# A change to a kernel

A Trainium2 kernel in raw Bass. Each change is traced through the code before it is run; then its result is given, and at the end why.

## The inputs

From the reference program:

~~~python
D_MODEL = 2048
BATCH = 1
SEQ = 256
DEPTH = 1
ATTN_WIDTH = D_MODEL // 2
ATTN_HEAD_DIM = 128
N_ATTN_HEADS = ATTN_WIDTH // ATTN_HEAD_DIM
SSM_WIDTH = D_MODEL - ATTN_WIDTH
SSM_HEAD_DIM = 64
N_SSM_HEADS = SSM_WIDTH // SSM_HEAD_DIM
N_SSM_GROUPS = 2
SSM_HEADS_PER_GROUP = N_SSM_HEADS // N_SSM_GROUPS
D_STATE = 128
SSM_CONV = 4
SSM_CHUNK = 256
SSM_CONV_CH = SSM_WIDTH + 2 * N_SSM_GROUPS * D_STATE
MOBA_BLOCK = 256
MOBA_TOPK = 3
MOBA_Q_CHUNK = 32
REL_BUCKETS = 32
REL_MAX_DIST = 128
FFN_DIM = 5632
FFN_CONV = 3
IN_COLS = 3 * ATTN_WIDTH + 2 * SSM_WIDTH + 2 * N_SSM_GROUPS * D_STATE + N_SSM_HEADS
EPS = 1e-6
D_MIX = D_MODEL
D_RWKV = D_MIX // 2
RWKV_HEAD = 64
RWKV_HEADS = D_RWKV // RWKV_HEAD
D_POOL = D_MIX - D_RWKV
POOL_WINDOWS = (2, 4, 8, 16)
N_POOL_GROUPS = len(POOL_WINDOWS)
POOL_GROUP = D_POOL // N_POOL_GROUPS
DECAY_LORA = max(32, int(round(1.8 * D_RWKV ** 0.5 / 32)) * 32)
AAA_LORA = max(32, int(round(1.8 * D_RWKV ** 0.5 / 32)) * 32)
def setup_inputs(seed=0):
    out = dict(first_inputs(seed))
    for name, value in second_inputs(seed + 1).items():
        if name != "x":
            out[name + "_2"] = value
    return out
def setup_inputs(seed=0):
    import zlib
    import numpy as np
    out = dict(_drawn_inputs(seed))
    spreads = {}
    factors = {'b_ada': 3.378,
     'norm_mix_g': 2.854,
     'attn_norm_g': 4.889,
     'conv_ssm_b': 8.0,
     'd_skip': 21.514,
     'ssm_norm_g': 4.38,
     'norm_ffn_g': 3.214,
     'conv_ffn_b': 8.0,
     'b_ada_2': 3.534,
     'w2_2': 2.808,
     'a0_2': 5.474,
     'ln_x_w_2': 5.15,
     'ln_x_b_2': 33.223,
     'pool_b_2': 21.428,
     'conv_b_2': 8.0,
     'pool_scale_2': 3.737,
     'norm2_g_2': 3.203}
    for name, (base, spread) in spreads.items():
        noise = np.random.default_rng([zlib.crc32(name.encode()), seed]).standard_normal(out[name].shape)
        drawn = base * np.exp(spread * noise) if base else spread * noise
        out[name] = jnp.asarray(drawn.astype(out[name].dtype))
    for name, factor in factors.items():
        out[name] = (out[name] * factor).astype(out[name].dtype)
    return out
~~~

## The kernel

This version passes the check below. Parts that the changes do not touch are left out, as marked.

~~~python
from contextlib import ExitStack
import numpy as np
import concourse.bass as bass
from concourse import mybir
F32 = mybir.dt.float32
F32R = mybir.dt.float32r
ALU = mybir.AluOpType
ACT = mybir.ActivationFunctionType
AX_X = mybir.AxisListType.X
P = 128
D = 2048
T = 256
KT = D // P
# ... lines 14 to 30 left out
FFN_A, FFN_B = 12, 10
# ... lines 32 to 34 left out
IN1, OUT1, UP1A, UP1B = 2, 10, 14, 26
C_LORA, C_POOL, C_RKV, OUT2, UP2A, UP2B = 36, 38, 42, 54, 70, 82
# ... lines 37 to 41 left out
U_UP1A = U_OUT1 + 16
U_DN1A = U_UP1A + 4 * FFN_A
U_UP1B = U_DN1A + 2 * FFN_A
# ... lines 45 to 49 left out
U_UP2A = U_OUT2 + 16
U_DN2A = U_UP2A + 4 * FFN_A
U_UP2B = U_DN2A + 2 * FFN_A
# ... lines 53 to 61 left out
MODS = 6 * KT
# ... lines 63 to 114 left out
    def add(self, ins):
        ins.then_inc(self.sem, 1)
        self.k += 1
# ... lines 118 to 122 left out
def build_program(nc, a, out):
    with ExitStack() as ctx:
        def sem(name):
            return ctx.enter_context(nc.semaphore(name))
        def sb(stack, name, shape, dt=F32):
            return stack.enter_context(nc.sbuf_tensor(name, shape, dt))
        with ExitStack() as under:
            w_lo = sb(under, "w_lo", [P, 4, UNIT], F32R)
        w_raw = sb(ctx, "w_raw", [P, 4, UNIT])
        w_hi = sb(ctx, "w_hi", [P, 4, UNIT], F32R)
        ada_raw = sb(ctx, "ada_raw", [P, 2, D])
        ada_c = sb(ctx, "ada_c", [P, D])
        with ExitStack() as under:
            rk_a = sb(under, "rk_a", [P, 4, T])
# ... lines 137 to 142 stand in the diff
            kept_raw = sb(under, "kept_raw", [P, 2, UNIT])
        with ExitStack() as under:
            cs_b = sb(under, "cs_b", [P, SSM_HEADS, T])
        with ExitStack() as under:
            prob_t_b = sb(under, "prob_t_b", [P, 4, 384])
        h_hi = sb(ctx, "h_hi", [P, KT, T], F32R)
        with ExitStack() as under:
            kept_hi = sb(under, "kept_hi", [P, 2, UNIT], F32R)
        with ExitStack() as under:
            x_tok = sb(under, "x_tok", [P, 2, WIDTH])
        with ExitStack() as under:
            prob_t_a = sb(under, "prob_t", [P, 4, 384])
        h_lo = sb(ctx, "h_lo", [P, KT, T], F32R)
        par = sb(ctx, "par", [P, NPAR])
        mod = sb(ctx, "mod", [P, 2 * MODS])
        gain = sb(ctx, "gain", [P, KT])
        half_shift = sb(ctx, "half_shift", [P, 1])
        ident = sb(ctx, "ident", [P, P])
        ones = sb(ctx, "ones", [P, P])
        with ExitStack() as under:
            scan_m = sb(under, "scan_m", [P, T])
            lora_wa = sb(under, "lora_wa", [P, 2, P])
        rstd = sb(ctx, "rstd", [P, 2, T])
        with ExitStack() as under:
            prod = sb(under, "prod", [P, 2, T])
        tmp = sb(ctx, "tmp", [P, 4, T])
        ps = ctx.enter_context(nc.psum_tensor("ps", [P, 8, 512], F32))
        with ExitStack() as s:
            first_raw = sb(s, "first_raw", [P, 4, D])
        with ExitStack() as s:
            with ExitStack() as under:
                mix_sq = sb(under, "mix_sq", [P, 12, T])
                mix_sum = sb(under, "mix_sum", [P, T])
            hid_hi = sb(s, "hid_hi", [P, 2 * FFN_A, T], F32R)
            hid_lo = sb(s, "hid_lo", [P, 2 * FFN_A, T], F32R)
            conv_y = sb(s, "conv_y", [P, 2, 4, T])
            silu_g = sb(s, "silu_g", [P, 2, T])
        with ExitStack() as s:
            with ExitStack() as under:
                sb(under, "xbc_heads", [P, HT, T])
                bias_b = sb(under, "bias_b", [P, 4, T])
                logit_b = sb(under, "logit_b", [P, 4, 384])
# ... lines 185 to 191 left out
            with ExitStack() as t:
                bias = [sb(t, "bias", [P, 4, T]), bias_b]
# ... lines 194 to 244 left out
        act_evac, dve_evac = sem("act_evac"), sem("dve_evac")
# ... lines 246 to 266 left out
        def pc(name, j):
            return par[:, bass.ds(PCOL[name] + j, 1)]
        made = {}
        def S(name):
            if name not in made:
                made[name] = sem(name)
            return made[name]
# ... lines 274 to 276 left out
        N_H1, N_SSM, N_ATT, N_F1, N_H2, N_POOL, N_RWKV, N_F2 = 0, 16, 24, 32, 48, 64, 72, 80
# ... lines 278 to 285 left out
        def bank(b, a0=0, a1=T):
            return ps[:, b, a0:a1]
        def chunk_runs(eng, c0, c1, e0, body):
            n = (c1 - c0) // 2
            if n >= 2:
                with eng.Fori(0, n) as i:
                    body(i * 2 + c0, (e0 + c0) % 2)
                    body(i * 2 + (c0 + 1), (e0 + c0 + 1) % 2)
                c0 += 2 * n
            for c in range(c0, c1):
                body(c, (e0 + c) % 2)
        def down_order(e_next):
            first = 8 * (e_next % 2)
# ... lines 299 to 301 left out
        def _(sp):
# ... lines 303 to 352 left out
            for b in range(2):
# ... lines 354 to 358 left out
                sp.dma_start(bias[b][:], src).then_inc(bias_in[b], 16)
# ... lines 360 to 446 left out
        def wkv_pe(pe, mm, pair, i):
# ... lines 448 to 573 left out
            for s, g, b in both:
                pe.wait_ge(S("u"), of(i, 4, 3, s))
                for k, src, n in ((0, u_tok[s], 0), (1, tok[s][:, 2], 2)):
                    for t in range(2):
                        for h, p in enumerate(HALVES):
                            for e, rows in enumerate(HALVES):
                                last = mm(ps[rows, b + h, T + t * 64:T + t * 64 + 64], src[p, t, rows],
                                          mats[s][p, 2 * e + t, n, :], start=k == 0 and t == 0, stop=k == 1 and t == 1,
                                          skip_group_check=True)
# ... lines 583 to 603 left out
        def _(pe):
            mm = nc.tensor.matmul
            pe.nop().then_inc(units_used, 2)
            def stat(s, tiles=None, b=0, more=False):
                if s:
                    pe.wait_ge(var_ready, s)
                for k in tiles or range(STATS[s]):
                    q = sq_base[s] + k
                    pe.wait_ge(sq_ready, q + 1)
                    mm(bank(b), ones[:], tmp[:, q % 4], start=k == 0 and not more, stop=k == STATS[s] - 1).then_inc(sq_used, 1)
            def three(o, hi, lo, r_hi, r_lo, first, last, **kw):
# ... lines 615 to 620 stand in the diff
                    pe.wait_ge(dve_evac, c + (e0 + 1))
                    for i in range(i0, 4):
                        pe.wait_ge(lo_ready, 4 * c + (u0 + i + 1))
                        pe.wait_ge(n_lo, min(n0 + (16 if kind == "tile" else 4 * i + 4), n_all))
                        w_h, w_l = w_hi[:, slot_of(i, u0)], w_lo[:, slot_of(i, u0)]
                        if kind == "tile":
                            for k in range(KT):
# ... lines 628 to 640 stand in the diff
                                for j in range(4):
                                    w = slice(kk * 512 + j * P, kk * 512 + j * P + P)
                                    last = three(bank(4 * par_ + j), w_h[:, w], w_l[:, w], h_hi[:, k],
                                                 h_lo[:, k], k == 0, k == KT - 1)
                        else:
                            for kk in range(4):
                                k = 4 * i + kk
                                w = slice(kk * 512, kk * 512 + 512)
                                for j in range(2):
                                    o, t = ps[:, 4 * par_ + j, :], slice(j * P, j * P + P)
                                    mm(o, h_hi[:, k, t], w_h[:, w], start=k == 0, stop=False)
                                    mm(o, h_lo[:, k, t], w_h[:, w], start=False, stop=False)
                                    last = mm(o, h_hi[:, k, t], w_l[:, w], start=False, stop=k == KT - 1)
                        last.then_inc(units_used, 1)
                return body
            def down(u0, hc0, e_next, n, name=None):
                def body(b, first=False):
                    for i in range(2 if first else 0, 4):
                        pe.wait_ge(hid_lo_s, 2 * b + (hc0 + i // 2 + 1))
                        pe.wait_ge(lo_ready, 4 * b + (u0 + i + 1))
                        w_h, w_l = w_hi[:, slot_of(i, u0)], w_lo[:, slot_of(i, u0)]
                        for j in range(16):
                            w = slice(j * P, j * P + P)
                            o = ps[:, j // 2, (j % 2) * T:(j % 2) * T + T]
                            last = three(o, w_h[:, w], w_l[:, w], at(hid_hi, 4 * b + i),
                                         at(hid_lo, 4 * b + i), False, False, skip_group_check=True)
                        last.then_inc(units_used, 1)
                order = down_order(e_next)
                pe.wait_ge(hid_lo_s, hc0 + 1)
                for half in range(2):
                    pe.wait_ge(act_evac, e_next + 1 + half)
                    pe.wait_ge(dve_evac, e_next + 1 + half)
                    for i in range(2):
                        pe.wait_ge(lo_ready, u0 + i + 1)
                        w_h, w_l = w_hi[:, slot_of(i, u0)], w_lo[:, slot_of(i, u0)]
# ... lines 676 to 684 left out
                if name is not None:
                    b = n // 4 - 1
                    pe.wait_ge(hid_lo_s, 2 * b + hc0 + 2)
                    pe.wait_ge(lo_ready, 4 * b + u0 + 2)
                    pe.wait_ge(S(name + "_kept_lo"), 2)
                    for j in down_order(e_next):
                        w = slice(j * P, j * P + P)
                        for i in range(4):
                            w_h, w_l = ((w_hi[:, slot_of(i, u0)], w_lo[:, slot_of(i, u0)]) if i < 2 else
# ... lines 694 to 706 left out
            def opens(n):
                pe.wait_ge(act_evac, n + 1)
                pe.wait_ge(dve_evac, n + 1)
            def pair(u, n, k0, first, n0=None, ks=(0, 8)):
# ... lines 711 to 713 left out
                w_h, w_l = w_hi[:, u % 4], w_lo[:, u % 4]
# ... lines 715 to 723 left out
            def lora_tile(i):
                u = U_LORA + i
                pe.wait_ge(lo_ready, u + 1)
                w_h, w_l = w_hi[:, u % 4], w_lo[:, u % 4]
# ... lines 728 to 736 left out
            for k in range(KT):
                pe.wait_ge(n_lo, N_H1 + k + 1)
                pe.wait_ge(lo_ready, U_QK + k + 1)
                w_h, w_l = w_hi[:, k % 4], w_lo[:, k % 4]
# ... lines 741 to 748 left out
            pe.wait_ge(act_evac, OUT1 + 2)
            pe.wait_ge(dve_evac, OUT1 + 2)
# ... lines 751 to 794 left out
                    h, o = 4 * b + i, 4 - 4 * b + i
                    mm(ps[:, o, 0:T], v_tok[:, 0, h * P:h * P + P], prob_t[b][:, i, 0:T], start=True, stop=False)
                    last = mm(ps[:, o, P:T], v_tok[:, 1, h * P:h * P + P], prob_t[b][:, i, T:384], start=False, stop=True)
                last.then_inc(S("pv"), 1)
            pe.wait_ge(S("att_out"), 2)
            stat(3)
            chunk_runs(pe, 0, 4, OUT1, chunk(U_OUT1, OUT1, N_ATT, "cols", N_F1))
# ... lines 802 to 812 stand in the diff
            lora_tile(0)
            lora_tile(1)
            opens(C_LORA + 1)
            lora_tile(2)
            for j in range(4):
                for h in range(2):
# ... lines 819 to 834 left out
            pe.wait_ge(wkv_con_in, 32)
            pe.wait_ge(S("lora_act"), 3)
            for i in range(HT // 2):
                wkv_pe(pe, mm, pair, i)
            for j in range(8):
                pair(U_OUT2 + 8 + j, OUT2 + 8 + j, 0, True, None if j else N_RWKV)
# ... lines 841 to 851 stand in the diff
            both = groups(i)
            units = [u[0] for u in beside(i)]
            after = beside(i + 1)[0][0] if i < 3 else units[6]
            if i:
                hi_unit(units[1])
                evac(i, 2)
            for s, g, b in both:
                act.wait_ge(S("wk_free"), g + 1)
            for s, g, b in both:
                act.wait_ge(S("lora_mm"), g + 1)
                A(wk[s][:, 0], ps[:, b, 0:T], ACT.Sigmoid, bias=pcol("w0", g))
                A(wk[s][:, 2], ps[:, b + 1, 0:T], ACT.Sigmoid, bias=pcol("a0", g)).then_inc(S("gates"), 1)
            for s, g, b in both:
                act.wait_ge(S("kk"), g + 1)
                A(wtmp[s][:, 3], wk[s][:, 3], ACT.Square).then_inc(S("kk_sq"), 1)
            act.wait_ge(dve_evac, rkv_chunk(i, 2)[0] + 3)
            if i == 3:
                act.nop().then_inc(act_evac, 16)
            for s, g, b in both:
                nc.scalar.copy(ar[s][:, 0], rkv_tile(i, 2, s)).then_inc(S("vc"), 1)
            hi_unit(units[2])
            for s, g, b in both:
                act.wait_ge(S("v_turned"), g + 1)
                nc.scalar.copy(tok[s][:, 2], ps[:, b + 2, T:512].rearrange("p (b t) -> p b t", b=2)).then_inc(S("v_tok"), 1)
# ... lines 876 to 878 left out
            for s, g, b in both:
                act.wait_ge(S("kk_floor"), g + 1)
                A(wtmp[s][:, 3], wtmp[s][:, 3], ACT.Ln, scale=float(2 ** LN_SHIFT)).then_inc(S("kk_ln"), 1)
            for s, g, b in both:
                act.wait_ge(S("kk_ln"), g + 1)
                A(wtmp[s][:, 3], wtmp[s][:, 3], ACT.Exp, scale=-0.5, bias=half_shift[:, 0:1]).then_inc(S("kk_rsqrt"), 1)
            for s, g, b in both:
# ... lines 886 to 888 left out
                A(wtmp[s][:, 0], wtmp[s][:, 0], ACT.Exp, scale=-EXPM05).then_inc(S("decay_exps"), 1)
# ... lines 890 to 893 left out
            for m in range(5):
                for s, g, b in both:
                    act.wait_ge(S("half"), of(i, 5, m, s))
                    nc.scalar.copy(wtmp[s][:, 2], ps[:, b + 2, 0:T]).then_inc(S("yt"), 1)
# ... lines 898 to 904 left out
                if m == 2:
                    for s, g, b in both:
                        act.wait_ge(S("mv_mm"), g + 1)
                        nc.scalar.copy(wtmp[s][:, 1], ps[:, b, 0:T]).then_inc(S("mv"), 1)
            for q in range(4):
                p = slice(64 * (q % 2), 64 * (q % 2) + 64)
                for s, g, b in both:
                    act.wait_ge(S("u_mm"), of(i, 4, q, s))
                    nc.scalar.copy(u_tok[s][p, q // 2, :], ps[p, b, P:T]).then_inc(S("u"), 1)
            if i == 2:
                act.wait_ge(n_t, N_RWKV + 4)
                act.wait_ge(units_used, U_OUT2 + 2)
                nc.scalar.copy(h_hi[:, HT:KT], pool_raw[:]).then_inc(n_hi, 8)
            for s, g, b in both:
                act.wait_ge(S("y_mm"), g + 1)
                nc.scalar.copy(wk[s][:, 0], ps[:, b + 2, 0:T]).then_inc(S("y_states"), 1)
            for s, g, b in both:
                act.wait_ge(S("y_centred"), g + 1)
                A(wtmp[s][:, 0], wk[s][:, 0], ACT.Square).then_inc(S("y_sq"), 1)
            if i == 2:
                nc.scalar.copy(h_hi[:, 0:4], y_raw[:]).then_inc(n_hi, 4)
            for s, g, b in both:
                act.wait_ge(S("y_var"), g + 1)
                A(wtmp[s][:, 1], wtmp[s][:, 1], ACT.Ln).then_inc(S("y_ln"), 1)
            for s, g, b in both:
                act.wait_ge(S("y_ln"), g + 1)
                A(wtmp[s][:, 1], wtmp[s][:, 1], ACT.Exp, scale=-0.5).then_inc(S("y_rsqrt"), 1)
            if i >= 2:
                for s, g, b in both:
                    act.wait_ge(n_t, N_RWKV + g + 1)
                    nc.scalar.copy(h_hi[:, g], wtmp[s][:, 2]).then_inc(n_hi, 1)
        @block.scalar
        def _(act):
            A = nc.scalar.activation
            act.nop().then_inc(act_evac, 2)
            def hi(c, i, u0):
                if absent(c, i, u0):
                    return
                slot = slot_of(i, u0)
                act.wait_ge(w_loaded[slot], 16 * c + 16 * ((u0 + i) // 4 + 1))
                act.wait_ge(units_used, 4 * c + (u0 + i - 1))
                nc.scalar.copy(w_hi[:, slot], w_raw[:, slot]).then_inc(hi_ready, 1)
            def hi_unit(u):
# ... lines 948 to 950 left out
                nc.scalar.copy(w_hi[:, u % 4], w_raw[:, u % 4]).then_inc(hi_ready, 1)
            def chunk_done(c, u0):
                act.wait_ge(units_used, 4 * c + (u0 + 4 + 2))
            def stat(s, tiles, dst_free):
                act.wait_ge(n_lo, dst_free)
                for k, src in enumerate(tiles):
                    q = sq_base[s] + k
                    if q >= 4:
                        act.wait_ge(sq_used, q - 3)
                    A(tmp[:, q % 4], src, ACT.Square).then_inc(sq_ready, 1)
            def root(s):
                act.wait_ge(var_ready, s + 1)
                A(rstd[:, s % 2], rstd[:, s % 2], ACT.Sqrt).then_inc(root_ready, 1)
            def norm(n0, dst, shifts):
# ... lines 965 to 982 stand in the diff
                for f in evac:
                    f(c1 - 1, (e0 + c1 - 1) % 2)
                if not ahead:
                    hi(0, 1, u_next)
            def none(c, par_):
                pass
# ... lines 989 to 991 left out
            A(ada_c[:], ada_c[:], ACT.Silu).then_inc(c_ready, 1)
# ... lines 993 to 997 left out
            for k in range(KT):
                act.wait_ge(n_t, N_H1 + k + 1)
                A(h_hi[:, k], tmp[:, k % 4], ACT.Identity, bias=mod[:, SHIFT_M + k:SHIFT_M + k + 1]).then_inc(n_hi, 1)
# ... lines 1001 to 1003 left out
            for e in range(2):
                nc.scalar.copy(qk[:, 8 * e:8 * e + 4].rearrange("p (b a) t -> p b (a t)", b=2),
                               ps[:, 4 * e:4 * e + 2, :]).then_inc(act_evac, 1)
            def in1_evac(c, par_):
                chunk_done(c, U_IN1)
                if c == 0:
                    act.wait_ge(units_used, U_IN1 + 7)
                    act.nop().then_inc(act_evac, 1)
                elif c < 4:
# ... lines 1013 to 1016 left out
                    last.then_inc(act_evac, 1)
                elif c < 6:
                    j = 4 * (c - 4)
                    A(z_ssm[:, j:j + 4], ps[:, 4 * par_:4 * par_ + 4, 0:T], ACT.Silu).then_inc(act_evac, 1)
                else:
                    o = 512 * (c - 6)
                    nc.scalar.copy(v_tok[:, 0, o:o + 512], ps[:, 4 * par_, :]).then_inc(act_evac, 1)
            def in1_silu(c, par_):
                if 1 <= c < 4:
                    act.wait_ge(dve_evac, c + (IN1 + 3))
                    A(xbc[:, 4 * (c - 1):4 * c], xbc[:, 4 * (c - 1):4 * c], ACT.Silu).then_inc(S("xbc_silu"), 1)
            for c in range(1, 8):
# ... lines 1029 to 1034 left out
                if c == 3:
                    act.wait_ge(S("dt_in"), 1)
                    A(sp_w[:, 1], sp_w[:, 1], ACT.Exp).then_inc(S("dt_exp"), 1)
                    act.wait_ge(par_in, 16)
                    A(sp_w[:, 4, 0:1], pcol("a_log", rows=16), ACT.Exp).then_inc(S("dt_exp"), 1)
# ... lines 1040 to 1042 left out
            def decay_diff(h):
# ... lines 1044 to 1047 left out
                for t in range(2):
                    last = A(lm[:, h % 4, 256 * t:256 + 128 * t], cs_b[:, h, 128 * t:T], ACT.Relu,
                             bias=dt_tok[:, 2 + t, h:h + 1], scale=-1.0)
# ... lines 1051 to 1053 left out
            for h in range(SSM_HEADS):
# ... lines 1055 to 1057 left out
                A(lm[:, h % 4], lm[:, h % 4], ACT.Exp, scale=-1.0).then_inc(S("decay"), 1)
# ... lines 1059 to 1075 left out
            def turned(b):
                act.wait_ge(S("probs_turned"), b + 1)
                nc.scalar.copy(prob_t[b][:], ps[:, 4 - 4 * b:8 - 4 * b, 0:384]).then_inc(S("prob_t"), 1)
            def attended(b):
                act.wait_ge(S("pv"), b + 1)
                nc.scalar.copy(qk[:, 4 * b:4 * b + 4], ps[:, 4 - 4 * b:8 - 4 * b, 0:T]).then_inc(S("att_out"), 1)
# ... lines 1082 to 1088 left out
            norm(N_SSM, HT, zero[:4])
            turned(1)
            attended(0)
            norm(N_SSM + 4, HT + 4, zero[:4])
            attended(1)
            act.wait_ge(S("att_out"), 2)
            stat(3, [qk[:, k] for k in range(HT)], N_ATT)
# ... lines 1096 to 1115 stand in the diff
            def down(u0, n, u_next=None, name=None):
                hi(0, 2, u0)
                hi(0, 3, u0)
                with act.Fori(1, n // 4 - (name is not None)) as b:
                    for i in range(4):
                        hi(b, i, u0)
                if name is not None:
# ... lines 1123 to 1126 left out
                if u_next is not None:
                    hi(0, 0, u_next)
                    hi(0, 1, u_next)
            hi(0, 2, U_OUT1)
            hi(0, 3, U_OUT1)
            for c in range(1, 4):
                hi(c, 0, U_OUT1)
                hi(c, 1, U_OUT1)
                chunk_done(c - 1, U_OUT1)
                act.nop().then_inc(act_evac, 1)
                hi(c, 2, U_OUT1)
                hi(c, 3, U_OUT1)
            for k in (0, 4, 8):
                act.wait_ge(dve_evac, OUT1 + 3 + k // 4)
                A(mix_sq[:, k:k + 4], x[:, k:k + 4], ACT.Square).then_inc(S("mix_sq"), 1)
            hi(0, 0, U_UP1A)
            hi(0, 1, U_UP1A)
            chunk_done(3, U_OUT1)
            act.nop().then_inc(act_evac, 1)
            act.wait_ge(n_lo, N_F1)
            act.wait_ge(dve_evac, UP1A + 2)
            stat(4, xs[12:16], N_F1)
            root(4)
            norm(N_F1, 0, [mod[:, SHIFT_F + k:SHIFT_F + k + 1] for k in range(KT)])
# ... lines 1151 to 1170 stand in the diff
                f(11, (UP1A + 11) % 2)
            down(U_DN1A, 2 * FFN_A, U_UP1B)
            stream(U_UP1B, UP1B, 0, FFN_B, hidden(UP1B, U_UP1B, FFN_A, "fcw"), U_DN1B)
            down(U_DN1B, 2 * FFN_B, name="mid")
            def tile_squares(name, n, order):
                for k, j in enumerate(order):
                    if name == "mid" and k in (4, 10):
# ... lines 1178 to 1182 left out
                    last = A(dst[:, 0:T], x[:, j], ACT.Square)
                    if n == 2:
                        last = A(dst[:, T:2 * T], x[:, j], ACT.Square, scale=pcol("final_g", j))
# ... lines 1186 to 1191 left out
            def lora_evac(tiles, c):
# ... lines 1193 to 1196 left out
                last.then_inc(act_evac, 1)
            def pool_evac(j):
                g, c = 3 - j, C_POOL + j
                act.wait_ge(units_used, U_POOL + 2 * j + 4)
                nc.scalar.copy(u_pool[:, 2 * g:2 * g + 2].rearrange("p a t -> p (a t)"), ps[:, c % 2, :]).then_inc(act_evac, 1)
            def rkv_evac(i, n):
# ... lines 1203 to 1207 left out
                last.then_inc(act_evac, 1)
# ... lines 1209 to 1215 left out
            act.wait_ge(dve_evac, C_LORA + 4)
            A(wa_in[0:64, :], wa_in[0:64, :], ACT.Tanh).then_inc(S("lora_act"), 1)
            A(g_in[:, 0], g_in[:, 0], ACT.Sigmoid).then_inc(S("lora_act"), 1)
            A(g_in[0:32, 1], g_in[0:32, 1], ACT.Sigmoid).then_inc(S("lora_act"), 1)
# ... lines 1220 to 1234 left out
            for j in range(8):
                hi_unit(U_OUT2 + 10 + j)
                act.wait_ge(dve_evac, OUT2 + 8 + j + 3)
                for k in (2 * j, 2 * j + 1):
                    q = sq_base[7] + k
                    act.wait_ge(sq_used, q - 3)
                    A(tmp[:, q % 4], xs[k], ACT.Square).then_inc(sq_ready, 1)
# ... lines 1242 to 1249 left out
        def wkv_dve(dve, steps, lo_unit, evac, add_half, i):
            V = nc.vector
            stt, ts, tt = V.scalar_tensor_tensor, V.tensor_scalar, V.tensor_tensor
# ... lines 1253 to 1263 left out
            dve.wait_ge(dve_evac, rkv_chunk(i, 1)[0] + 3)
            for s, g, b in both:
                ts(KK[s], rkv_tile(i, 1, s), pcol("k_k", g), None, ALU.mult).then_inc(S("kk"), 1)
# ... lines 1267 to 1312 left out
            dve.wait_ge(dve_evac, rkv_chunk(i, 2)[0] + 3)
# ... lines 1314 to 1381 left out
            if i == 2:
                dve.wait_ge(n_hi, N_POOL + 8)
                tt(h_lo[:, HT:KT], pool_raw[:], h_hi[:, HT:KT].bitcast(F32), ALU.subtract).then_inc(n_lo, 8)
# ... lines 1385 to 1387 left out
            if i == 2:
                dve.wait_ge(n_hi, N_RWKV + 4)
                tt(h_lo[:, 0:4], y_raw[:], h_hi[:, 0:4].bitcast(F32), ALU.subtract).then_inc(n_lo, 4)
# ... lines 1391 to 1401 left out
            for s, g, b in both:
                dve.wait_ge(n_t, N_RWKV + g + 1)
                if i >= 2:
                    dve.wait_ge(n_hi, N_RWKV + g + 1)
                    tt(h_lo[:, g], wtmp[s][:, 2], h_hi[:, g].bitcast(F32), ALU.subtract).then_inc(n_lo, 1)
# ... lines 1407 to 1409 left out
        def _(dve):
            V = nc.vector
            stt, ts, tt = V.scalar_tensor_tensor, V.tensor_scalar, V.tensor_tensor
            steps = Steps(dve, dve_step)
            dve.nop().then_inc(dve_evac, 2)
            def lo(c, i, u0):
                if absent(c, i, u0):
                    return
                slot = slot_of(i, u0)
                dve.wait_ge(hi_ready, 4 * c + (u0 + i + 1))
                tt(w_lo[:, slot], w_raw[:, slot], w_hi[:, slot].bitcast(F32), ALU.subtract).then_inc(lo_ready, 1)
# ... lines 1421 to 1423 left out
            def chunk_done(c, u0):
                dve.wait_ge(units_used, 4 * c + (u0 + 4 + 2))
            def ada(pair, slot):
                dve.wait_ge(ada_loaded[slot], 8 * pair - 8 * slot - 8 * (ADA_FIRST - 2))
                ada_sum(pair, ada_raw[:, slot])
# ... lines 1429 to 1437 left out
            def var(s, width, b=0):
                dve.wait_ge(sq_used, sq_base[s + 1])
                ts(rstd[:, s % 2], bank(b), 1.0 / width, EPS, ALU.mult, ALU.add).then_inc(var_ready, 1)
            def inverse(s):
                dve.wait_ge(root_ready, s + 1)
                V.reciprocal(rstd[:, s % 2], rstd[:, s % 2]).then_inc(rstd_ready, 1)
                dve.wait_ge(rstd_ready, s + 1)
            def norm(n0, s, src, gains, shifts, dst):
                for k0 in range(0, len(src), 4):
# ... lines 1447 to 1450 left out
                    for k in range(k0, k0 + 4):
                        dve.wait_ge(n_hi, n0 + k + 1)
                        stt(out=h_lo[:, dst + k], in0=tmp[:, (n0 + k) % 4], scalar=shifts[k],
                            in1=h_hi[:, dst + k].bitcast(F32), op0=ALU.add, op1=ALU.subtract).then_inc(n_lo, 1)
            def gains_of(scale0, name):
                mod_bias(scale0 - KT, 2 * KT)
                steps.link(stt(out=gain[:], in0=mod[:, scale0:scale0 + KT], scalar=1.0, in1=pcol(name, 0, KT),
                               op0=ALU.add, op1=ALU.mult))
                return [gain[:, k:k + 1] for k in range(KT)]
            def finish(c, e0, evac, u_next, ahead=True):
                lo(0, 0, u_next)
                if ahead:
                    lo(0, 1, u_next)
                for f in evac:
                    f(c, (e0 + c) % 2)
                if not ahead:
                    lo(0, 1, u_next)
            def stream(u0, e0, c0, c1, evac, p0, pairs, u_next=None, ahead=True):
                def some_ada(c, i, odd):
                    for q in ada_after(pairs, i):
                        ada(pairs * c + (p0 - pairs * c0 + q), (p0 + q + pairs * (odd - c0)) % 2)
                for i in range(4):
# ... lines 1473 to 1478 stand in the diff
                    lo(c, 1, u0)
                    evac[0](c - 1, 1 - par_)
                    some_ada(c, 1, (par_ - e0) % 2)
                    lo(c, 2, u0)
                    evac[1](c - 1, 1 - par_)
                    some_ada(c, 2, (par_ - e0) % 2)
# ... lines 1485 to 1491 stand in the diff
                def body(c, par_):
                    for i in range(4):
# ... lines 1494 to 1499 stand in the diff
            xs = [x[:, k] for k in range(KT)]
            zero = [pcol("zero")] * KT
            dve.wait_ge(c_ready, 1)
            dve.wait_ge(par_in, 16)
            steps.link(ts(gain[:], pcol("b_ada", SCALE_M, KT), 1.0, None, ALU.add))
            for q in range(2 * AHEAD):
# ... lines 1506 to 1508 left out
            for k in range(KT):
# ... lines 1510 to 1513 left out
                m, g = slice(SHIFT_M + k, SHIFT_M + k + 1), slice(k, k + 1)
# ... lines 1515 to 1528 left out
            for e in range(2):
                V.tensor_copy(qk[:, 8 * e + 4:8 * e + 8].rearrange("p (b a) t -> p b (a t)", b=2),
                              ps[:, 4 * e + 2:4 * e + 4, :]).then_inc(dve_evac, 1)
            def in1_evac(c, par_):
# ... lines 1533 to 1537 left out
                elif c < 4:
                    dve.wait_ge(act_evac, c + (IN1 + 3))
                    for d in range(1, 4):
                        for i in range(4):
# ... lines 1542 to 1545 left out
                            if d == 3 and i == 3:
                                last.then_inc(dve_evac, 1)
# ... lines 1548 to 1551 left out
                elif c < 6:
                    dve.nop().then_inc(dve_evac, 1)
                else:
                    o = 512 * (c - 6)
                    V.tensor_copy(v_tok[:, 1, o:o + 512], ps[:, 4 * par_ + 1, :]).then_inc(dve_evac, 1)
# ... lines 1557 to 1585 left out
            for c in range(8):
                for i in range(4):
# ... lines 1588 to 1591 left out
                    if c == 1 and i == 2:
                        dve.wait_ge(units_used, U_IN1 + 7)
                        dve.nop().then_inc(dve_evac, 1)
# ... lines 1595 to 1669 left out
            norm(N_ATT, 3, [qk[:, k] for k in range(HT)], [pcol("attn_g", k) for k in range(HT)], zero, 0)
            def add_to_x(u0, gate0):
                def f(c, par_):
                    chunk_done(c, u0)
                    for i in range(4):
                        last = stt(out=at(x, 4 * c + i), in0=bank(4 * par_ + i), scalar=col(mod, 4 * c + (gate0 + i)),
                                   in1=at(x, 4 * c + i), op0=ALU.mult, op1=ALU.add)
# ... lines 1677 to 1694 stand in the diff
                def rest(c, par_):
# ... lines 1696 to 1702 stand in the diff
                    if k > 1:
                        dve.wait_ge(S(name + "_sum"), k - 1)
                    tt(square_sum(n), square_sum(n) if k > 1 else squares(0, n), squares(k, n), ALU.add).then_inc(S(name + "_sum"), 1)
                for k, j in enumerate(order):
                    if name == "mid" and k in (5, 11):
                        lo_unit(U_LORA + k // 11)
                    dve.wait_ge(S(name + "_tile"), k // 2 * 2 + 2)
                    stt(out=x[:, j], in0=ps[:, j // 2, (j % 2) * T:(j % 2) * T + T], scalar=mod[:, gate0 + j:gate0 + j + 1],
# ... lines 1711 to 1717 left out
            def down(u0, n, gate0, p0, pairs, e_next, done, u_next=None, name=None):
                def some_ada(b, i):
                    for q in ada_after(pairs, i):
                        ada(pairs * b + (p0 + q), (pairs * b + p0 + q) % 2)
                def body(b):
                    for i in range(4):
                        lo(b, i, u0)
                        some_ada(b, i)
# ... lines 1726 to 1754 left out
            lo_unit(U_UP1A)
# ... lines 1756 to 1758 left out
            dve.wait_ge(dve_evac, UP1A + 2)
            gains = gains_of(SCALE_F, "ffn_g")
            var(4, D)
            lo_unit(U_UP1A + 1)
            inverse(4)
            norm(N_F1, 4, xs, gains, [mod[:, SHIFT_F + k:SHIFT_F + k + 1] for k in range(KT)], 0)
            ev = hidden(UP1A, 0, "fcw")
            stream(U_UP1A, UP1A, 0, 8, ev, 80, 2)
            def up1a_body(c, par_, pairs=2):
# ... lines 1768 to 1781 stand in the diff
            ada(MODS + 1, 1)
            chunk_runs(dve, 9, 12, UP1A, up1a_body)
            finish(11, UP1A, ev, U_DN1A)
            down(U_DN1A, 2 * FFN_A, GATE_F, 104, 3, UP1B, 8, U_UP1B)
            stream(U_UP1B, UP1B, 0, FFN_B, hidden(UP1B, FFN_A, "fcw"), 122, 2, U_DN1B)
            down(U_DN1B, 2 * FFN_B, GATE_F, 142, 3, C_LORA, None, name="mid")
            gains = gains_of(MODS + SCALE_M, "mix_g2")
# ... lines 1789 to 1795 left out
            steps.link(ts(rstd[:, 1], ps[:, 0, 0:T], EPS / D, EPS * EPS, ALU.mult, ALU.add))
            stt(out=rstd[:, 1], in0=ps[:, 0, T:512], scalar=1.0 / D, in1=rstd[:, 1], op0=ALU.mult,
                op1=ALU.add).then_inc(var_ready, 1)
            ts(rstd[:, 0], ps[:, 0, 0:T], 1.0 / D, EPS, ALU.mult, ALU.add).then_inc(var_ready, 1)
# ... lines 1800 to 1808 left out
            def lora_evac(tiles, c):
                dve.wait_ge(act_evac, c + 3)
# ... lines 1811 to 1814 left out
                last.then_inc(dve_evac, 1)
            def pool_group(j):
                g, c = 3 - j, C_POOL + j
                dve.nop().then_inc(dve_evac, 1)
                dve.wait_ge(act_evac, c + 3)
# ... lines 1820 to 1828 left out
            def rkv_evac(i, n):
                c, u = rkv_chunk(i, n)
                dve.wait_ge(act_evac, c + 3)
# ... lines 1832 to 1835 left out
                last.then_inc(dve_evac, 1)
            def add_half(j):
# ... lines 1838 to 1842 left out
                last.then_inc(dve_evac, 1)
# ... lines 1844 to 1902 left out
            ev = hidden(UP2A, FFN_A + FFN_B, "fcw2")
# ... lines 1904 to 1911 left out
            ts(rstd[:, 0], bank(0), 1.0 / D, EPS, ALU.mult, ALU.add).then_inc(var_ready, 1)
# ... lines 1913 to 1958 left out
def lay_out(i):
# ... lines 1960 to 1978 left out
    ada = [i[n][0].T.reshape(MODS, P, D)
# ... lines 1980 to 2027 left out
~~~

## The check

Each version is built for the chip and then run in the instruction-level simulator with its race detector on. The run must end, and the outputs must be finite and agree with the reference within bounds. A version can fail by a data race, a semaphore race, a deadlock, NaN or inf, wrong values, a read of memory that it has not written, or a refusal by the build. The simulator fills memory that was never written with NaN and refuses most reads of bytes that still belong to an earlier tile. The race detector takes semaphore waits and drains, with what follows from them, as order. Queue order serves between TensorE's matmuls and transposes, except in the row-tile case below; on another engine it does not order a compute instruction's write after an earlier compute instruction's read, whatever the distance. It also counts as data races, when nothing orders them, two engines on one PSUM bank and 32-partition quadrant, reads included; two matmuls from different row tiles of one tiling mode into one bank and quadrant; and two Pool instructions in which different Q7 cores both read or both write the same 16 partitions, the cores being counted from each operand's start partition. A wait on an engine's compute instruction covers its earlier compute instructions. Most reads of SBUF or PSUM bytes last written under another tensor's name are refused, padding included.

## Change 1, to the kernel above

~~~diff
--- before.py
+++ after.py
@@ -137,6 +137,8 @@
             y_raw = sb(under, "y_raw", [P, 4, T])
             pool_raw = sb(under, "pool_raw", [P, HT, T])
         x = sb(ctx, "x", [P, KT, T])
+        with ExitStack() as under:
+            h_both = sb(under, "h_both", [P, 2, KT, T], F32R)
         with ExitStack() as under:
             kept_lo = sb(under, "kept_lo", [P, 2, UNIT], F32R)
         with ExitStack() as under:
@@ -615,6 +617,10 @@
                 mm(o, hi, r_hi, start=first, stop=False, **kw)
                 mm(o, hi, r_lo, start=False, stop=False, **kw)
                 return mm(o, lo, r_hi, start=False, stop=last, **kw)
+            def wide(b, hi, lo, k, first):
+                mm(ps[:, b, :].rearrange("p (a t) -> p a t", a=2), hi, h_both[:, :, k], start=first, stop=False,
+                   skip_group_check=True)
+                return mm(ps[:, b, T:512], lo, h_hi[:, k], start=False, stop=False, skip_group_check=True)
             def chunk(u0, e0, n0, kind, n_all=UNITS, i0=0, added=None):
                 def body(c, par_):
                     pe.wait_ge(act_evac, c + (e0 + 1))
@@ -628,13 +634,18 @@
                                 w = slice(k * P, k * P + P)
                                 last = three(bank(4 * par_ + i), w_h[:, w], w_l[:, w], h_hi[:, k], h_lo[:, k],
                                              k == 0, k == KT - 1)
-                        elif kind == "cols" and added is not None and i == 0:
+                        elif kind == "wide" and added is not None and i == 0:
                             for j in range(4):
                                 pe.wait_ge(down_evac, added + j + 1)
                                 for k in range(4):
                                     w = slice(k * 512 + j * P, k * 512 + j * P + P)
-                                    last = three(bank(4 * par_ + j), w_h[:, w], w_l[:, w], h_hi[:, k], h_lo[:, k],
-                                                 k == 0, False)
+                                    last = wide(4 * par_ + j, w_h[:, w], w_l[:, w], k, k == 0)
+                        elif kind == "wide":
+                            for kk in range(4):
+                                k = 4 * i + kk
+                                for j in range(4):
+                                    w = slice(kk * 512 + j * P, kk * 512 + j * P + P)
+                                    last = wide(4 * par_ + j, w_h[:, w], w_l[:, w], k, k == 0)
                         elif kind == "cols":
                             for kk in range(4):
                                 k = 4 * i + kk
@@ -802,11 +813,11 @@
             pe.wait_ge(S("mix_sum"), 1)
             mm(bank(0), ones[:], mix_sum[:], start=True, stop=False)
             stat(4, more=True)
-            chunk_runs(pe, 0, FFN_A, UP1A, chunk(U_UP1A, UP1A, N_F1, "cols"))
+            chunk_runs(pe, 0, FFN_A, UP1A, chunk(U_UP1A, UP1A, N_F1, "wide"))
             down(U_DN1A, 0, UP1B, 2 * FFN_A)
-            chunk(U_UP1B, UP1B, N_F1, "cols", added=0)(0, UP1B % 2)
+            chunk(U_UP1B, UP1B, N_F1, "wide", added=0)(0, UP1B % 2)
             pe.wait_ge(down_evac, 8)
-            chunk_runs(pe, 1, FFN_B, UP1B, chunk(U_UP1B, UP1B, N_F1, "cols"))
+            chunk_runs(pe, 1, FFN_B, UP1B, chunk(U_UP1B, UP1B, N_F1, "wide"))
             down(U_DN1B, FFN_A, C_LORA, 2 * FFN_B, "mid")
             sums("mid", 2)
             opens(C_LORA)
@@ -841,11 +852,11 @@
                 if j >= 2:
                     stat(7, (2 * j - 4, 2 * j - 3), 7)
             stat(7, (12, 13, 14, 15), 7)
-            chunk_runs(pe, 0, FFN_A, UP2A, chunk(U_UP2A, UP2A, N_F2, "cols"))
+            chunk_runs(pe, 0, FFN_A, UP2A, chunk(U_UP2A, UP2A, N_F2, "wide"))
             down(U_DN2A, FFN_A + FFN_B, UP2B, 2 * FFN_A)
-            chunk(U_UP2B, UP2B, N_F2, "cols", added=8)(0, UP2B % 2)
+            chunk(U_UP2B, UP2B, N_F2, "wide", added=8)(0, UP2B % 2)
             pe.wait_ge(down_evac, 16)
-            chunk_runs(pe, 1, FFN_B, UP2B, chunk(U_UP2B, UP2B, N_F2, "cols"))
+            chunk_runs(pe, 1, FFN_B, UP2B, chunk(U_UP2B, UP2B, N_F2, "wide"))
             down(U_DN2B, 2 * FFN_A + FFN_B, UP2B + FFN_B, 2 * FFN_B, "end")
             sums("end", 1)
         def wkv_act(act, A, hi_unit, evac, i):
@@ -965,18 +976,21 @@
                 for k in range(len(shifts)):
                     act.wait_ge(n_t, n0 + k + 1)
                     A(h_hi[:, dst + k], tmp[:, (n0 + k) % 4], ACT.Identity, bias=shifts[k]).then_inc(n_hi, 1)
+            def up_body(u0, ev):
+                def body(c, par_):
+                    hi(c, 0, u0)
+                    hi(c, 1, u0)
+                    ev[0](c - 1, 1 - par_)
+                    hi(c, 2, u0)
+                    ev[1](c - 1, 1 - par_)
+                    hi(c, 3, u0)
+                    ev[2](c - 1, 1 - par_)
+                    ev[3](c - 1, 1 - par_)
+                return body
             def stream(u0, e0, c0, c1, evac, u_next, ahead=True):
                 hi(c0, 2, u0)
                 hi(c0, 3, u0)
-                def body(c, par_):
-                    hi(c, 0, u0)
-                    hi(c, 1, u0)
-                    evac[0](c - 1, 1 - par_)
-                    hi(c, 2, u0)
-                    evac[1](c - 1, 1 - par_)
-                    hi(c, 3, u0)
-                    evac[2](c - 1, 1 - par_)
-                chunk_runs(act, c0 + 1, c1, e0, body)
+                chunk_runs(act, c0 + 1, c1, e0, up_body(u0, evac))
                 hi(0, 0, u_next)
                 if ahead:
                     hi(0, 1, u_next)
@@ -1096,20 +1110,23 @@
             root(3)
             norm(N_ATT, 0, zero[:8])
             def hidden(e0, u0, hc0, par_name):
+                def small(c, par_):
+                    chunk_done(c, u0)
+                    nc.scalar.copy(tmp[:], ps[:, 4 * par_:4 * par_ + 4, T:512]).then_inc(act_evac, 1)
                 def taps(c, par_):
-                    chunk_done(c, u0)
+                    act.wait_ge(dve_evac, c + (e0 + 3))
                     for i in range(4):
                         o = 16 * c + 4 * i + 16 * (hc0 % (FFN_A + FFN_B))
-                        last = A(conv_y[:, par_, i], bank(4 * par_ + i), ACT.Identity, bias=pc(par_name, o + 3),
+                        last = A(conv_y[:, par_, i], tmp[:, i], ACT.Identity, bias=pc(par_name, o + 3),
                                  scale=pc(par_name, o + 2))
-                    last.then_inc(act_evac, 1)
+                    last.then_inc(S("conv_open"), 1)
                 def silu(c, par_):
-                    act.wait_ge(dve_evac, c + (e0 + 3))
+                    act.wait_ge(S("conv_done"), c + (hc0 + 1))
                     A(silu_g[:], conv_y[:, par_, 0:2], ACT.Silu).then_inc(hid_silu, 1)
                 def upper(c, par_):
                     act.wait_ge(hid_prod, c + (hc0 + 1))
                     nc.scalar.copy(hid_hi[:, bass.ds(2 * c, 2)], prod[:]).then_inc(hid_hi_s, 1)
-                return (taps, silu, upper)
+                return (small, taps, silu, upper)
             def hi_kept(name, k):
                 act.wait_ge(S(f"{name}_kept_in{k}"), 16)
                 nc.scalar.copy(kept_hi[:, k], kept_raw[:, k]).then_inc(S(name + "_kept_hi"), 1)
@@ -1151,20 +1168,10 @@
             ev = hidden(UP1A, U_UP1A, 0, "fcw")
             hi(0, 2, U_UP1A)
             hi(0, 3, U_UP1A)
-            def up_body(e0, u0, ev):
-                def body(c, par_):
-                    hi(c, 0, u0)
-                    hi(c, 1, u0)
-                    ev[0](c - 1, 1 - par_)
-                    hi(c, 2, u0)
-                    ev[1](c - 1, 1 - par_)
-                    hi(c, 3, u0)
-                    ev[2](c - 1, 1 - par_)
-                return body
-            chunk_runs(act, 1, 9, UP1A, up_body(UP1A, U_UP1A, ev))
+            chunk_runs(act, 1, 9, UP1A, up_body(U_UP1A, ev))
             act.wait_ge(c2_in, 16)
             A(ada_c[:], ada_c[:], ACT.Silu).then_inc(c_ready, 1)
-            chunk_runs(act, 9, 12, UP1A, up_body(UP1A, U_UP1A, ev))
+            chunk_runs(act, 9, 12, UP1A, up_body(U_UP1A, ev))
             hi(0, 0, U_DN1A)
             hi(0, 1, U_DN1A)
             for f in ev:
@@ -1473,6 +1480,17 @@
                     if i >= 2:
                         lo(c0, i, u0)
                     some_ada(c0, i, c0 % 2)
+                def up(c, par_):
+                    lo(c, 0, u0)
+                    lo(c, 1, u0)
+                    evac[0](c - 1, 1 - par_)
+                    some_ada(c, 2, (par_ - e0) % 2)
+                    lo(c, 2, u0)
+                    evac[1](c - 1, 1 - par_)
+                    some_ada(c, 3, (par_ - e0) % 2)
+                    evac[2](c - 1, 1 - par_)
+                    lo(c, 3, u0)
+                    evac[3](c - 1, 1 - par_)
                 def body(c, par_):
                     lo(c, 0, u0)
                     some_ada(c, 0, (par_ - e0) % 2)
@@ -1485,7 +1503,7 @@
                     lo(c, 3, u0)
                     evac[2](c - 1, 1 - par_)
                     some_ada(c, 3, (par_ - e0) % 2)
-                chunk_runs(dve, c0 + 1, c1, e0, body)
+                chunk_runs(dve, c0 + 1, c1, e0, up if len(evac) == 4 else body)
                 if u_next is not None:
                     finish(c1 - 1, e0, evac, u_next, ahead)
             def plain_body(u0, evac):
@@ -1494,6 +1512,7 @@
                         lo(c, i, u0)
                         if i:
                             evac[i - 1](c - 1, 1 - par_)
+                    evac[3](c - 1, 1 - par_)
                 return body
             def none(c, par_):
                 pass
@@ -1677,18 +1696,21 @@
                     last.then_inc(dve_evac, 1)
                 return (f, none, none)
             def hidden(e0, hc0, par_name):
+                def add(c, par_):
+                    dve.wait_ge(act_evac, c + (e0 + 3))
+                    tt(tmp[:], ps[:, 4 * par_:4 * par_ + 4, 0:T], tmp[:], ALU.add).then_inc(dve_evac, 1)
                 def taps(c, par_):
-                    dve.wait_ge(act_evac, c + (e0 + 3))
+                    dve.wait_ge(S("conv_open"), c + (hc0 + 1))
                     for d in (1, 2):
                         for i in range(4):
                             o = 16 * c + 4 * i + 16 * (hc0 % (FFN_A + FFN_B))
-                            last = stt(out=conv_y[:, par_, i, d:T], in0=ps[:, 4 * par_ + i, 0:T - d],
+                            last = stt(out=conv_y[:, par_, i, d:T], in0=tmp[:, i, 0:T - d],
                                        scalar=pc(par_name, o + 2 - d), in1=conv_y[:, par_, i, d:T], op0=ALU.mult,
                                        op1=ALU.add)
                         if d == 1:
                             last.then_inc(hid_tap, 1)
                             dve.wait_ge(hid_tap, c + (hc0 + 1))
-                    last.then_inc(dve_evac, 1)
+                    last.then_inc(S("conv_done"), 1)
                 def product(c, par_):
                     dve.wait_ge(hid_silu, c + (hc0 + 1))
                     tt(prod[:], silu_g[:], conv_y[:, par_, 2:4], ALU.mult).then_inc(hid_prod, 1)
@@ -1696,7 +1718,7 @@
                     dve.wait_ge(hid_hi_s, c + (hc0 + 1))
                     tt(hid_lo[:, bass.ds(2 * c, 2)], prod[:], hid_hi[:, bass.ds(2 * c, 2)].bitcast(F32),
                        ALU.subtract).then_inc(hid_lo_s, 1)
-                return (taps, product, rest)
+                return (add, taps, product, rest)
             def down_by_tile(gate0, order, name, n):
                 def add_square(k):
                     dve.wait_ge(S(name + "_sq"), k + 1)
@@ -1768,14 +1790,15 @@
                 lo(c, 0, U_UP1A)
                 lo(c, 1, U_UP1A)
                 ev[0](c - 1, 1 - par_)
+                if pairs:
+                    ada(2 * c + (98 - 18), 0)
                 lo(c, 2, U_UP1A)
                 ev[1](c - 1, 1 - par_)
                 if pairs:
-                    ada(2 * c + (98 - 18), 0)
+                    ada(2 * c + (99 - 18), 1)
+                ev[2](c - 1, 1 - par_)
                 lo(c, 3, U_UP1A)
-                ev[2](c - 1, 1 - par_)
-                if pairs:
-                    ada(2 * c + (99 - 18), 1)
+                ev[3](c - 1, 1 - par_)
             up1a_body(8, (UP1A + 8) % 2, 0)
             dve.wait_ge(c_ready, 2)
             ada(MODS, 0)
~~~

### Trace

1. The hunks in order.
 - Allocation: `h_both` `[P, 2, KT, T]` F32R, in an `under` stack after `x`.
 - PE: new `wide`, writing both halves of a PSUM bank from `h_both[:, :, k]` and `h_hi[:, k]`.
 - PE `chunk`: the `added` case moves to kind "wide", and a general "wide" case appears.
 - PE calls: UP1A, UP1B, UP2A and UP2B switch from "cols" to "wide".
 - ACT: `up_body` becomes shared, calls `ev[0]` to `ev[3]`, and is used by `stream`.
 - ACT `hidden`: new `small` copies the upper halves to `tmp`; `taps` reads `tmp`; new semaphores `conv_open` and `conv_done`.
 - ACT UP1A: the local `up_body` is removed.
 - DVE `stream`: `up` is chosen when `len(evac) == 4`; `plain_body` gains `evac[3]`.
 - DVE `hidden`: new `add`, and `taps` reads `tmp`.
 - DVE `up1a_body`: `ada` calls move and `ev[3]` is added.

2. Placement of `h_both`. One `[P, KT, T]` F32R tensor takes 16*256*4 = 16,384 bytes per partition, so `h_both` takes 32,768. Its stack closes at once, which frees the bytes. `h_hi = sb(ctx, "h_hi", ...)` then starts at the same address, since the intermediate `under` tensors are freed too. `h_lo` follows, with only freed `kept_hi`, `x_tok` and `prob_t_a` between. On a stack-like allocator, `h_both[:, 0]` is the bytes of `h_hi` and `h_both[:, 1]` those of `h_lo`. The layout intent is sound and the live total does not grow.

3. Is the `wide` operand legal? `h_both[:, :, k]` is `[P, 2, T]` with steps 4096 and 1, so partitions come from dim 0 only, and 4096 fits the 16-bit step field mentioned by the Trainium skill's SBUF page. The moving count is 2*256 = 512, the output is one 2 KiB bank, and both sides have shape `[P, 2, 256]`. Nothing here is refused on the printed lines.

4. Are the sums right? At k = 0 the first matmul has `start=True`, which clears the bank's bits and writes 512 columns. The second, `start=False` into `T:512`, adds `lo * h_hi` onto `hi * h_lo`. For k = 1 to 15 both add. The lower half holds `hi*h_hi`, the upper `hi*h_lo + lo*h_hi`. Each j has its own bank 4*par_+j, so no second start clears it; the `added` case covers k = 0..3 once per j and the general case covers i = 1..3. The arithmetic closes.

5. Who writes `h_both` before its first read? Among the writers shown are ACT `A(h_hi[:, dst + k], tmp[...], ACT.Identity, ...)` with `n_hi`, and DVE `stt(out=h_lo[:, dst + k], ...)` with `n_lo`. Both write under the names `h_hi` and `h_lo`. No added line has `h_both` as output. The unchanged text cannot name it either, because the diff introduces the name and every line it adds is printed. The sole use is the read in `wide`.
 First trip: UP1A, c = 0, i = 0. PE passes `n_lo >= min(N_F1 + 16, UNITS)` and the weights' `lo_ready`, then reads `h_both[:, :, 0]`. These bytes were last written as `h_hi[:, 0]` and `h_lo[:, 0]` by the FFN norm. Ordering is present, but the check refuses most reads of bytes last written under another tensor's name. The condition holds for every k and every schedule.

6. Could another aliased pair show such reads succeed? `kept_hi` lies over `h_hi`, yet it is written by `nc.scalar.copy(kept_hi[:, k], ...)` before use; `mix_sq` is likewise written by ACT under its own name. These reuse space without reading through a foreign name, so they offer no counterexample.

7. Would anything stop earlier, such as PSUM handoff in `hidden`? For c = 0, `small` waits `units_used >= u0 + 6`, two of which come from the initial nop, so all four units are done. It reads banks 4*par_ to 4*par_+3 and raises `act_evac` to e0+3. DVE `add` waits `c + (e0 + 3)`, then reads the lower halves and raises `dve_evac` to e0+3. ACT and DVE therefore do not read one bank together. PE's chunk 2 waits `act_evac` and `dve_evac` at e0+3, after both reads. `add` has one PSUM input and one SBUF input, which is legal.

8. Is `tmp` overwritten too soon? ACT `taps` waits `dve_evac >= c+e0+3`, reads `tmp`, and raises `conv_open` to c+hc0+1. DVE `taps` waits for that, reads `tmp` twice, and raises `conv_done`. ACT `silu` waits `conv_done >= c+hc0+1` before `small(c+1)` is reached on ACT. A middle trip, c = 5 in UP1A, gives 6 on both semaphores; the last, c = 11, gives 12. UP1B starts with hc0 = 12 and needs 13. The counts agree. The norm's earlier `tmp` reads precede `n_lo`, which PE waited for before its units finished.

9. Can the new order deadlock? ACT runs small, taps, silu, upper; DVE runs add, taps, product, rest; each wait names the preceding stage of the other engine. The weight work beside it, `hi(c, 3)` before `silu` and `lo(c, 3)` before `rest`, matches: DVE `rest(c-1)` waits for `upper(c-1)`, and `hi(c, 3)` is earlier on ACT. DVE `up` calls `some_ada` for 2 and 3 only. `ada_after` is left out, but the old `up1a_body` also placed its two pairs at those positions. The order closes on the printed lines.

10. `plain_body` now indexes `evac[3]`, and ACT `stream` always uses a four-step body. Whether a three-element evac reaches either is in lines left out; nothing is concluded from them.

11. Forecast: arithmetic, semaphores and PSUM ownership hold. The first certain fault is the first matmul of UP1A reading `h_both`, whose bytes were written only as `h_hi` and `h_lo`. The simulator should refuse that read as bytes belonging to another tensor.

Verdict before the run: it reads memory that it has not written, or goes out of bounds (chance of passing: 6 in 100).

### Result

The version read memory that it had not written, or went out of bounds.

~~~text
RuntimeError: Attempt to read data for sbuf tensor h_both (id: 15) accessed memory that's potentially conflicting with
  - h_hi (line 128, 
~~~

## Trying a fix

Step 5 found it: the message's `h_both` (id 15) is read over bytes written as `h_hi` (line 128; text cut there). One owner is needed. Likewise `prod` lies over `tmp`, so `small(c)` must wait for `rest(c - 1)`, which step 8 missed.

~~~diff
--- before.py
+++ after.py
@@ -139,6 +139,4 @@
         x = sb(ctx, "x", [P, KT, T])
         with ExitStack() as under:
-            h_both = sb(under, "h_both", [P, 2, KT, T], F32R)
-        with ExitStack() as under:
             kept_lo = sb(under, "kept_lo", [P, 2, UNIT], F32R)
         with ExitStack() as under:
@@ -148,12 +146,14 @@
         with ExitStack() as under:
             prob_t_b = sb(under, "prob_t_b", [P, 4, 384])
-        h_hi = sb(ctx, "h_hi", [P, KT, T], F32R)
-        with ExitStack() as under:
-            kept_hi = sb(under, "kept_hi", [P, 2, UNIT], F32R)
-        with ExitStack() as under:
-            x_tok = sb(under, "x_tok", [P, 2, WIDTH])
-        with ExitStack() as under:
-            prob_t_a = sb(under, "prob_t", [P, 4, 384])
-        h_lo = sb(ctx, "h_lo", [P, KT, T], F32R)
+        with ExitStack() as below:
+            sb(below, "h_first", [P, KT, T], F32R)
+            with ExitStack() as under:
+                kept_hi = sb(under, "kept_hi", [P, 2, UNIT], F32R)
+            with ExitStack() as under:
+                x_tok = sb(under, "x_tok", [P, 2, WIDTH])
+            with ExitStack() as under:
+                prob_t_a = sb(under, "prob_t", [P, 4, 384])
+        h_both = sb(ctx, "h_both", [P, 2, KT, T], F32R)
+        h_hi, h_lo = h_both[:, 0], h_both[:, 1]
         par = sb(ctx, "par", [P, NPAR])
         mod = sb(ctx, "mod", [P, 2 * MODS])
@@ -1113,4 +1113,5 @@
                 def small(c, par_):
                     chunk_done(c, u0)
+                    act.wait_ge(hid_lo_s, c + hc0)
                     nc.scalar.copy(tmp[:], ps[:, 4 * par_:4 * par_ + 4, T:512]).then_inc(act_evac, 1)
                 def taps(c, par_):
~~~

Norm writes and `wide` reads now share one tensor; its 32,768 bytes replace two times 16,384, and `h_first` keeps the overlaid tensors at their addresses. The new wait counts c + hc0 earlier `rest` calls, each needing only `upper` of that chunk, already issued, so no cycle arises. Risks are left-out lines that need `h_hi` as a tensor, the moved `ada` calls, and further overlays on `tmp`. Chance of passing: 77 in 100.

The patched version passed the check.

The pass confirms that the shared allocation and the added wait suffice together; neither was tested alone, nor was a chip used. For the name, the patch gives the same bytes one owner: by the declaration order the addresses stay as they were, so this part satisfies the check's rule and likely changes nothing that a chip would do. The wait does change the order: ACT's `small(c)` now follows DVE's `rest(c - 1)`, which removes the hazard over `prod`. The forecast's "needing only `upper`" is false: on DVE `rest` also stands behind `lo(c, 3)`. The forecast named left-out lines as a risk.

## Why change 1 failed

The rule that decides the reported case is the check's own: most reads of SBUF or PSUM bytes last written under another tensor's name are refused, and this matmul's read of `h_both` was. Before the change, `h_hi` and `h_lo` were each written and read through one live tensor. By the declaration order the addresses likely coincide, so on a chip this read would likely have returned the intended bytes (not run).

The second hazard was found by reading, and no run showed it. A write on ACT and a read on DVE of the same bytes need an order between them, here by a semaphore. `prod` is freed just before `tmp` is allocated, so it likely covers `tmp[:, 0:2]`. That was harmless while `hidden` left `tmp` alone. In the failing version `small` writes `tmp` while `rest` of the previous chunk may still read `prod`; on a chip that could spoil `hid_lo`.

The trace in hindsight. Step 5 decided it: no added line writes under `h_both`, and `wide` reads it. Step 5 is also false in "`n_lo >= min(N_F1 + 16, UNITS)`": for "wide" at i = 0 the bound is min(32 + 4, UNITS), since 16 belongs to "tile". Step 6 is false in "`kept_hi` lies over `h_hi`": it is declared after `h_hi` and freed before `h_lo`, so it lies over `h_lo`. In step 11's "arithmetic, semaphores and PSUM ownership hold", the semaphore part rests on step 8, which followed `tmp` by name and missed `prod` in its bytes. Step 11's "written only as `h_hi` and `h_lo`" is too strong: by the declaration order `prob_t_b` and `x_tok` lie in those bytes too, and what counts is the last writer. `small(c)` waits for units up to `lo(c, 3)`, and DVE issues that before `rest(c - 1)`, so the unit count does not cover `rest`. Step 9 is too wide in "each wait names the preceding stage of the other engine": `small` waits for PE's units, and DVE `taps` also waits for its own `hid_tap`. It also leans on the left-out `ada_after`; step 10 concludes nothing from left-out lines. The first run settles the name question. The patched version passed with the wait in place, so no run shows whether the check would have reported the `prod` overlap without it.

To carry over. When a change adds a second name over existing SBUF bytes, check that each read finds bytes last written under the name that it reads by; when it gives an old buffer such as `tmp` a new use, check which tensors from closed stacks lie in its bytes and are still in use.
